# A change to a kernel

A Trainium2 kernel in raw Bass. Each change is traced through the code before it is run; then its result is given, and at the end why.

## The inputs

From the reference program:

~~~python
D_MODEL = 1024
BATCH = 1
SEQ = 256
DEPTH = 1
N_HEADS_ATTN = 8
HEAD_DIM = 64
ATTN_WIDTH = N_HEADS_ATTN * HEAD_DIM
IDX_HEADS = 8
IDX_DIM = 32
TOPK_MAX = 256
Q_BLOCK = 128
CONV_WIDTH = D_MODEL - ATTN_WIDTH
CONV_GROUPS = 8
CONV_K = 3
MIX_WIDTH = ATTN_WIDTH + CONV_WIDTH
ROPE_THETA = 500000.0
ROPE_DIM = HEAD_DIM // 4
D_FF = ((-(-8 * D_MODEL // 3)) + 255) // 256 * 256
DEEPNORM_ALPHA = (2.0 * DEPTH) ** 0.25
DEEPNORM_BETA = (8.0 * DEPTH) ** -0.25
EPS = 1e-5
NEG_INF = -1e30
IN_SPLITS = (ATTN_WIDTH, HEAD_DIM, HEAD_DIM, IDX_HEADS * IDX_DIM, IDX_DIM, IDX_HEADS,
             CONV_WIDTH, CONV_WIDTH, CONV_WIDTH)
IN_COLS = sum(IN_SPLITS)
DEPTH_2 = 2
N_MIXERS = 4
N_PER_MIXER = tuple((DEPTH_2 - m + N_MIXERS - 1) // N_MIXERS for m in range(N_MIXERS))
PLE_DIM = 256
ROPE_THETA_2 = 10000.0
EPS_2 = 1e-6
D_FF_2 = (-((-8 * D_MODEL) // 3) + 255) // 256 * 256
GLA_HEADS = 4
GLA_DK = D_MODEL // 2
GLA_DV = D_MODEL
GLA_HK = GLA_DK // GLA_HEADS
def setup_inputs(seed=0):
    out = dict(first_inputs(seed))
    for name, value in second_inputs(seed + 1).items():
        if name != "x":
            out[name + "_2"] = value
    return out
def setup_inputs(seed=0):
    import zlib
    import numpy as np
    out = dict(_drawn_inputs(seed))
    spreads = {}
    factors = {'ple_norm_2': 5.684,
     'gla_b_gate_f_2': 8.0,
     'gla_b_gate_b_2': 8.0,
     'diff_g_q_2': 3.644,
     'diff_g_k_2': 3.703,
     'diff_lam_q1_2': 2.864,
     'diff_lam_k1_2': 5.567,
     'diff_lam_k2_2': 6.176,
     'diff_g_sub_2': 2.796}
    for name, (base, spread) in spreads.items():
        noise = np.random.default_rng([zlib.crc32(name.encode()), seed]).standard_normal(out[name].shape)
        drawn = base * np.exp(spread * noise) if base else spread * noise
        out[name] = jnp.asarray(drawn.astype(out[name].dtype))
    for name, factor in factors.items():
        out[name] = (out[name] * factor).astype(out[name].dtype)
    return out
~~~

## The kernel

This version passes the check below. Parts that the changes do not touch are left out, as marked.

~~~python
from contextlib import ExitStack
import numpy as np
import concourse.bass as bass
from concourse import mybir
F32 = mybir.dt.float32
F32R = mybir.dt.float32r
ALU = mybir.AluOpType
ACT = mybir.ActivationFunctionType
AX = mybir.AxisListType.X
P = 128
T = 256
D = 1024
# ... lines 13 to 16 left out
HD = 64
# ... lines 18 to 27 left out
LAMBDA_INIT = 0.8 - 0.6 * float(np.exp(-0.3))
# ... lines 29 to 32 left out
ROWS_A = [("b_ada", 48), ("ln1_g", 8), ("ln1_b", 8), ("ln2_g", 8), ("ln2_b", 8),
          ("attn_norm_g", 4), ("conv_norm_g", 4), ("conv_w", 12)]
ROWS_B = [("norm_mix_2", 16), ("norm_ffn_2", 16), ("ple_norm_2", 16), ("gla_b_gate_f_2", 4),
# ... lines 36 to 38 left out
    at, n = {}, 0
    for name, k in rows:
        at[name] = n
        n += k
    return at, n
COL_A, NA = column_of(ROWS_A)
COL_B, NB = column_of(ROWS_B)
# ... lines 46 to 103 left out
    for ph in phases:
        ph.s0, ph.j0, ph.tile0, ph.used0 = len(slabs), used["split"] // 4, tile, used[ph.by]
        if ph.slot is None:
            ph.slot = 1 - slot
        ph.landed, ph.free = [], []
# ... lines 109 to 118 left out
    for n, ph in enumerate(phases):
        ph.next = next((q for q in phases[n + 1:] if q.split), None) if ph.ahead else None
# ... lines 121 to 149 left out
class Steps:
    def __init__(self, eng, own):
        self.eng, self.own, self.n = eng, own, {}
    def seen(self, sem, k=1):
        self.n[sem.name] = self.n.get(sem.name, 0) + k
    def next(self, sem, k=1):
        self.seen(sem, k)
        self.eng.wait_ge(sem, self.n[sem.name])
# ... lines 158 to 160 left out
    def did(self, ins, sem=None):
        sem = sem or self.own
        self.seen(sem)
        ins.then_inc(sem, 1)
    def link(self, ins, sem=None):
        self.did(ins, sem)
        self.again(sem)
class Banks:
# ... lines 169 to 173 left out
    def claim(self, b, sem):
        self.settle(b)
        self.n[sem.name] = self.n.get(sem.name, 0) + 1
        self.last[b.name] = (sem, self.n[sem.name])
        return self.n[sem.name]
# ... lines 179 to 181 left out
def build(nc, a, out, stop=None):
    ctx = ExitStack()
    with ctx:
# ... lines 185 to 188 left out
        place = {}
        def sb(name, words, dt=F32, at=None):
            o = taken[0] if at is None else at
            if at is None:
                taken[0] += (words + 7) // 8 * 8
            assert o + words <= ARENA, (name, o + words)
            place[name] = o
            return nc.alloc_sbuf_tensor_at(name, [P, words], dt, offset=BASE + 4 * o)
# ... lines 197 to 201 left out
        cols_a, cols_b = sb("cols_a", NA), sb("cols_b", NB)
        mod = sb("mod", 48)
        fold = sb("fold", 48)
        c_act = sb("c_act", 8)
        lam_in = sb("lam_in", 4 * HD)
        lam = sb("lam", 8)
# ... lines 208 to 218 left out
        p_hi, p_lo = sb("p_hi", 2 * 2 * T, F32R), sb("p_lo", 2 * 2 * T, F32R)
        mean = sb("mean", T)
        sq_sum = sb("sq_sum", T)
        rstd = sb("rstd", T + 2)
        work = sb("work", 2048)
        acthi, actlo = sb("acthi", FT * T, F32R), sb("actlo", FT * T, F32R)
        U = place["acthi"]
        xin, pin = sb("xin", 2048, at=place["work"]), sb("pin", 1024, at=U)
        rows_a, rows_b, rows_c = (sb(f"rows_{n}", P, at=U + 1024 + P * i) for i, n in enumerate("abc"))
        early = [sb(f"early{i}", SLAB, at=U + 1408 + SLAB * i) for i in range(2)]
        sq, pp = sb("sq", 2048, at=U), sb("pp", 2048, at=U + 4096)
        rope_in, rope_out = sb("rope_in", 2048, at=U), sb("rope_out", 2048, at=U + 2048)
        vtok = sb("vtok", 2 * 72, at=U + 4096)
        gc = sb("gc", 4 * T, at=U + 4352)
        upad = sb("upad", 4 * (T + 2), at=U + 5376)
        conv = sb("conv", 4 * T, at=U + 6408)
        mixed = sb("mixed", KT * T, at=U + 7432)
        relu = sb("relu", 2 * 384, at=U + 9480)
        score, kept = sb("score", 384, at=U + 10248), sb("kept", 384, at=U + 10632)
        mix_sq = sb("mix_sq", KT * T, at=U)
        W = place["work"]
# ... lines 240 to 244 left out
        g_q, g_k = sb("g_q", 1024, at=U), sb("g_k", 1024, at=U + 1024)
        g_o = sb("g_o", 2048, at=U)
        g_v, g_r = sb("g_v", 2048, at=U + 2048), sb("g_r", 2048, at=U + 4096)
        g_la = [sb(f"g_la{d}", 1024, at=U + 6144 + 1024 * d) for d in range(2)]
        g_b = [sb(f"g_b{d}", 1024, at=U + 8192 + 1024 * d) for d in range(2)]
        g_ke = [sb(f"g_ke{d}", 1024, at=W + 1024 * d) for d in range(2)]
        g_m, g_st = sb("g_m", 512, at=U + 10240), sb("g_st", 512, at=U + 10752)
        g_sq = sb("g_sq", 2048, at=U + 6144)
        g_rs = sb("g_rs", 1024, at=U + 8192)
        O = place["om"]
# ... lines 255 to 257 left out
        g_z = sb("g_z", T, at=place["mean"])
        d_q, d_k = sb("d_q", 2048, at=U), sb("d_k", 2048, at=U + 2048)
        d_v, d_o = sb("d_v", 2048, at=U + 4096), sb("d_o", 2048, at=U + 6144)
        d_p, d_pt = sb("d_p", 2048, at=U + 8192), sb("d_pt", 1024, at=U + 10240)
        d_sq, d_rs = sb("d_sq", 1024, at=U + 8192), sb("d_rs", 1024, at=U + 9216)
        d_t1, d_t2 = sb("d_t1", 512, at=U + 10240), sb("d_t2", 512, at=U + 10752)
        d_nsq = sb("d_nsq", 2048, at=U)
        o_tok = sb("o_tok", 2048, at=O)
        G = [ctx.enter_context(nc.psum_tensor(f"gemm{i}", [P, 512], F32)) for i in range(4)]
        X = [ctx.enter_context(nc.psum_tensor(f"aux{i}", [P, 512], F32)) for i in range(4)]
# ... lines 268 to 274 left out
        params_in, gates_in, const_in, x_in = sem("params_in"), sem("gates_in"), sem("const_in"), sem("x_in")
        set_zero = sem("set_zero")
# ... lines 277 to 279 left out
        tile_done = sem("tile_done")
        dve_read = sem("dve_read")
        act_step, dve_step, pool_step = sem("act_step"), sem("dve_step"), sem("pool_step")
        setup_t, c_ready_t, c_ready, p_in = sem("setup_t"), sem("c_ready_t"), sem("c_ready"), sem("p_in")
        lam_sum, lam_exp = sem("lam_sum"), sem("lam_exp")
# ... lines 285 to 289 left out
        rope_src, rope_cos, rot_done, rot_read, roped = (
            sem("rope_src"), sem("rope_cos"), sem("rot_done"), sem("rot_read"), sem("roped"))
        v_src, gc_ready, idx_done, relu_done, idx_acc = (
            sem("v_src"), sem("gc_ready"), sem("idx_done"), sem("relu_done"), sem("idx_acc"))
        mixed_ready, mod_done, mod_read = sem("mixed_ready"), sem("mod_done"), sem("mod_read")
# ... lines 295 to 319 left out
        def B(name, t=0, n=1):
            return cols_b[:, COL_B[name] + t:COL_B[name] + t + n]
        def tl(buf, t, n=1, w=T):
            if isinstance(t, int):
                return buf[:, t * w:(t + n) * w]
            return buf[:, bass.ds(t * w, n * w)]
# ... lines 326 to 328 left out
        def v3(ap, n):
            return ap.rearrange("p (r n) -> p r n", r=n)
        ident = C("ident")
# ... lines 332 to 368 left out
        sources = {
            **{f"ada{i}": columns(ada, 512 * i) for i in range(12)},
            "in_q": columns(w_in, 0), "in_idx": idx_slab, "in_v": v_slab,
# ... lines 372 to 403 left out
        def _(sp):
            sp.dma_start(rows_c[0:KT, :], a["c"][0].rearrange("(r n) -> r n", n=P)).then_inc(c_in, 16)
            sp.dma_start(ident, a["shape_constants"][:, 0:P]).then_inc(c_in, 16)
            for ph in PHASES:
                if not on(ph.name):
                    break
                if ph.by == "pool":
                    continue
                if not ph.ring:
                    i = int(ph.name[3:]) - 2
                    for dst, src in sources[ph.name](0, early[i]):
                        sp.dma_start(dst, src).then_inc(early_in[i], 16)
                    continue
                def load(at, ph=ph):
                    slot = (ph.slot + at.parity) % 2
                    if ph.free[0 if at.it is not None else at.i] is not None:
                        by = {f[0] for f in (ph.free[1:] if at.it is not None else [ph.free[at.i]])}
                        assert len(by) == 1
                        done = reader_done[by.pop()]
                        sp.wait_ge(done, at.of([f[1] if f else 0 for f in ph.free]))
                    for dst, src in sources[ph.name](at.i, slot):
                        sp.dma_start(dst, src).then_inc(landed[slot], 16)
                rounds(sp, ph, load)
                if ph.name == "ada1":
                    sp.wait_ge(params_in, 16 * (len(ROWS_A) + len(ROWS_B) + 4))
                    sp.dma_start(v3(xin[:, :], 2), a["x"][0].rearrange("(t p) n -> p t n", p=P)).then_inc(x_in, 16)
            if stop is None:
                for tt in range(TT):
                    sp.wait_ge(out_read, 2 * (tt + 1))
                    sp.dma_start(out[0, tt * P:(tt + 1) * P, :], tl(o_tok, tt, w=D)).then_inc(stored, 16)
                sp.wait_ge(stored, 16 * TT)
        @block.gpsimd
        def _(pool):
            me = Steps(pool, pool_step)
            me.did(pool.memset(ones[:, :], 1.0), set_zero)
            me.did(pool.memset(eps[:, 0:1], EPS1), set_zero)
            me.did(pool.memset(eps[:, 1:2], EPS2), set_zero)
            def rope_cosines(r):
                src, tiles, cos = ((2, (0, 1), "cos_q"), (4, (2, 3), "cos_q"), (8, (4, 7), None), (8, (5, 6), "cos_i"))[r]
                pool.wait_ge(rope_src, src)
                if r == 0:
                    pool.wait_ge(const_in, 16)
                if cos:
                    me.did(pool.tensor_tensor(v3(tl(rope_out, tiles[0], 2), 2), v3(tl(rope_in, tiles[0], 2), 2),
# ... lines 448 to 451 left out
            if on("in_q"):
                pool.wait_ge(res_in, 4)
                pool.wait_ge(mod_set, 1)
                for t in range(KT):
                    me.did(pool.tensor_scalar(tl(om, t), tl(res, t), mod[:, 8 + t:9 + t], mod[:, t:t + 1],
                                              ALU.mult, ALU.add), om_ready)
# ... lines 458 to 461 left out
            def sum_slab(i):
# ... lines 463 to 465 left out
                me.link(pool.tensor_tensor(w[:, 0:2048], w[:, 0:2048], w[:, 2048:4096], ALU.add))
                me.link(pool.tensor_tensor(w[:, 0:1024], w[:, 0:1024], w[:, 1024:2048], ALU.add))
                wait(pool, mod_done, half_free(i))
                pool.wait_ge(olo_ready, KT)
                me.did(pool.tensor_tensor(tl(macc, mod_half(i), w=512), w[:, 0:512], w[:, 512:1024], ALU.add), pool_summed)
# ... lines 471 to 481 left out
            def ffn(k):
                ph = PH[f"gate_up{k}"]
                n0 = FT * k
                def body(at):
                    for j in range(2):
# ... lines 487 to 492 left out
                        if not (isinstance(t, int) and t == 0):
                            wait(pool, acthi_ready, n)
                            pool.tensor_tensor(tl(actlo, t - 1), tl(prod, 1 - j), tl(acthi, t - 1).bitcast(F32),
                                               ALU.subtract).then_inc(actlo_ready, 1)
                rounds(pool, ph, body)
                wait(pool, acthi_ready, n0 + FT)
                pool.tensor_tensor(tl(actlo, FT - 1), tl(prod, 1), tl(acthi, FT - 1).bitcast(F32),
                                   ALU.subtract).then_inc(actlo_ready, 1)
            SQ_BEFORE = {"gla_z": 4 + 4 + 4, "gate_up1": GH, "gate_up2": 4}
            def skip_squares(name):
                me.seen(sq_ready, SQ_BEFORE[name])
            def sum_squares():
                me.next(sq_ready, 2)
                me.did(pool.tensor_tensor(sq_sum[:, :], tl(sq, 0), tl(sq, 1), ALU.add))
                for t in range(2, KT):
                    me.next(sq_ready)
                    me.again()
                    ins = pool.tensor_tensor(sq_sum[:, :], sq_sum[:, :], tl(sq, t), ALU.add)
# ... lines 511 to 519 left out
            def late_tiles(n):
                pool.wait_ge(sd_ready, (5, 6)[n])
                for t in (4, 6):
                    me.did(pool.tensor_tensor(v3(tl(res, t, 2), 2), v3(tl(res, t, 2), 2), bc(rstd[:, 0:T], 2),
# ... lines 524 to 527 left out
            if on("gla_z"):
# ... lines 529 to 532 left out
                for d in range(2):
                    me.link(pool.memset(seg[d][:, :], 1.0))
                    edge = 0 if d == 0 else CH - 1
                    me.did(pool.memset(v3(seg[d][:, :], 16)[:, :, edge:edge + 1], 0.0), seg_ready)
# ... lines 537 to 554 left out
            if on("diff_v"):
                for r in range(8):
# ... lines 557 to 560 left out
                    me.did(pool.tensor_tensor(v3(d_t1[:, :], 2), v3(tl(buf, t, 2), 2), bc(C("cos_d", T), 2),
# ... lines 562 to 565 left out
                ffn(2)
            if on("ple_proj2"):
                sum_squares()
                ple(2)
        @block.scalar
        def _(act):
            me = Steps(act, act_step)
            for rows, spec in ((rows_a, ROWS_A), (rows_b, ROWS_B)):
                n = 0
                for name, k in spec:
                    ap = a[name]
                    flat_ap = ap.rearrange(" ".join("abc"[:len(ap.shape)]) + " -> (" + " ".join("abc"[:len(ap.shape)]) + ")")
                    act.dma_start(rows[n:n + k, :], flat_ap.rearrange("(r n) -> r n", n=P)).then_inc(params_in, 16)
                    n += k
            for n, name in enumerate(("diff_lam_q1_2", "diff_lam_k1_2", "diff_lam_q2_2", "diff_lam_k2_2")):
                act.dma_start(lam_in[:, n * HD:(n + 1) * HD], a[name].to_broadcast([P, HD])).then_inc(params_in, 16)
            act.dma_start(wgate[0:RANK, :], a["gla_w_gate_f_2"][0]).then_inc(gates_in, 16)
            act.dma_start(wgate[32:32 + RANK, :], a["gla_w_gate_b_2"][0]).then_inc(gates_in, 16)
            act.wait_ge(c_ready_t, 1)
            me.did(act.activation(c_act[:, :], X[3][:, 48:56], ACT.Silu), c_ready)
            act.wait_ge(params_in, 16 * (len(ROWS_A) + len(ROWS_B) + 4))
            for n, bank in enumerate((X[0], X[1], X[2], G[1])):
                me.next(setup_t)
                me.did(act.activation(tl(res, n, w=512), bank[:, :], ACT.Copy), res_in)
            act.wait_ge(early_in[1], 16)
            act.dma_start(const[:, P:NC], a["shape_constants"][:, P:NC]).then_inc(const_in, 16)
            act.dma_start(pin[:, :].rearrange("p (l t n) -> p l t n", l=2, t=2),
                          a["p_2"].rearrange("l b (t p) n -> p l (b t) n", p=P)).then_inc(p_in, 16)
# ... lines 594 to 617 left out
            def root(bank, n, scale, e, dst, done=stat_done, ready=sd_ready):
                me.next(done)
                me.link(act.activation(dst, bank[:, 0:n], ACT.Ln, bias=eps[:, e:e + 1], scale=scale))
                me.did(act.activation(dst, dst, ACT.Exp, scale=-0.5), ready)
            def roots(pairs, scale, e, done=stat_done, ready=sd_ready):
# ... lines 623 to 626 left out
                for bank, dst in pairs:
                    me.did(act.activation(dst, dst, ACT.Exp, scale=-0.5), ready)
# ... lines 629 to 635 left out
            act.wait_ge(set_zero, 3)
            if on("in_q"):
                for q in range(4):
                    split(PH["in_q"], At(0), q)
                act.wait_ge(mod_set, 1)
                me.again(res_in)
                for t in range(KT):
# ... lines 643 to 650 stand in the diff
                    bank, n = bank_of(ph, at, t)
                    kw = {"scale": scale_of(t)} if scale_of else {}
                    me.did(act.activation(dst_of(at, t), bank[:, 0:n], ACT.Copy, **kw), sem_)
                return one
            def gemm(name, one=None, after=None):
                if not on(name):
                    return
                ph = PH[name]
                def body(at):
                    for t in range(ph.tiles):
                        for q in quarters(ph, t):
                            ahead(ph, at, q)
                        if one:
                            one(ph, at, t)
                        if after:
                            after(at, t)
                rounds(act, ph, body)
            def scale_by_c(i):
                ph = PH[f"ada{i}"]
                act.wait_ge(side_in, 16 * (POOL_SLABS.index(i) + 1))
                for k in range(KT):
                    w = raw[ph.slot][:, 512 * k:512 * (k + 1)]
# ... lines 673 to 678 stand in the diff
                scale_by_c(4)
            gemm("in_gc", evac(lambda at, t: tl(gc, t), gc_ready))
            if on("in_hc"):
# ... lines 682 to 692 left out
            if on("ada11"):
# ... lines 694 to 696 left out
                for i in range(NH + 1):
                    if i < NH:
                        me.next(max_ready)
                        for qt, (c0, n) in enumerate(((0, P), (P, 2 * P))):
                            ap = logit[:, 384 * (i % 2) + c0:384 * (i % 2) + c0 + n]
                            ins = act.activation(ap, ap, ACT.Exp, bias=neg_max[:, 2 * (i % 2) + qt:2 * (i % 2) + qt + 1],
# ... lines 703 to 729 left out
            def ffn(k):
# ... lines 731 to 736 left out
                def after(at, t):
# ... lines 738 to 743 left out
                    act.activation(tl(sg, j), tl(gt, j), ACT.Silu).then_inc(silu_done, 1)
# ... lines 745 to 757 left out
            if on("gla_v"):
                for d in range(2):
                    act.wait_ge(la_read, 2 * d + 2)
                    me.link(act.activation(g_b[d][:, :], g_la[d][:, :], ACT.Abs))
                    me.link(act.activation(g_b[d][:, :], g_b[d][:, :], ACT.Exp, scale=-1.0))
# ... lines 763 to 770 left out
            def gla_after(at, t):
                if at.i == 1 and t == 0:
                    for d in range(2):
                        me.next(b_ready)
                        me.did(act.activation(g_la[d][:, :], g_b[d][:, :], ACT.Exp, scale=1.0 / TAU), grow_ready)
                        me.did(act.activation(g_ke[d][:, :], g_b[d][:, :], ACT.Exp, scale=-1.0 / TAU), grow_ready)
                if at.i == 1 and t == 1:
                    for d in range(2):
                        me.next(dist_ready)
                        me.did(act.activation(g_b[d][:, :], g_b[d][:, :], ACT.Exp, scale=1.0 / TAU), fall_ready)
            gemm("gla_v", v_evac, gla_after)
            gemm("gla_r")
            if on("out1"):
                for d in range(2):
                    act.wait_ge(r_ready, 4 * (d + 1))
                    me.did(act.activation(tl(g_r, 4 * d, 4), tl(g_r, 4 * d, 4), ACT.Silu), r_act)
# ... lines 787 to 832 left out
            if on("out2"):
                for i in range(NH + 1):
                    if i < NH:
                        me.next(max_ready)
                        for c in range(2):
                            for qt in range(2):
# ... lines 839 to 841 left out
                                ins = act.activation(tl(d_p, 4 * (i % 2) + 2 * c + qt),
                                                     G[2 * (i % 2) + c][:, qt * T:(qt + 1) * T], ACT.Exp,
# ... lines 844 to 859 left out
        def _(dve):
            me = Steps(dve, dve_step)
            def low(ph, at, q):
# ... lines 863 to 865 left out
                dve.tensor_tensor(wlo[hslot][:, q * w:(q + 1) * w], raw[slot][:, q * w:(q + 1) * w],
                                  whi[hslot][:, q * w:(q + 1) * w].bitcast(F32), ALU.subtract).then_inc(lo_ready, 1)
            def gemm(name, one=None, after=None):
                if not on(name):
                    return
                ph = PH[name]
                def body(at):
                    for t in range(ph.tiles):
                        nxt = follow(ph, at)
                        if nxt is not None and on(nxt[0].name):
                            for q in quarters(ph, t):
                                low(*nxt, q)
                        if one:
                            wait(dve, tile_done, at.lin(ph.tile0 + t + 1, ph.tiles))
                            one(at, t, bank_of(ph, at, t)[0])
                        if after:
                            after(at, t)
                rounds(dve, ph, body)
            def prep(make, order=range(KT), free=None):
                if free:
                    wait(dve, tile_done, free)
                def rest(t):
                    me.next(ohi_ready)
                    me.did(dve.tensor_tensor(tl(olo, t), tl(om, t), tl(ohi, t).bitcast(F32), ALU.subtract), olo_ready)
# ... lines 890 to 896 left out
            def modulate(i):
# ... lines 898 to 905 left out
                me.link(dve.tensor_scalar(acc, src[:, 0:512], c_act[:, 0:1], None, ALU.mult))
                for k in range(1, KT - 1):
                    me.link(dve.scalar_tensor_tensor(acc, src[:, 512 * k:512 * (k + 1)], c_act[:, k:k + 1], acc,
                                                     ALU.mult, ALU.add))
                k = KT - 1
                me.did(dve.scalar_tensor_tensor(acc, src[:, 512 * k:512 * (k + 1)], c_act[:, k:k + 1], acc,
                                                ALU.mult, ALU.add), dve_summed)
            dve.wait_ge(set_zero, 3)
            dve.wait_ge(c_ready, 1)
            modulate(0)
            modulate(1)
            dve.wait_ge(setup_t, 5)
            me.seen(setup_t, 5)
            me.did(dve.tensor_copy(cols_b[:, :], G[0][:, P:P + NB]))
            me.did(dve.tensor_copy(cols_a[:, :], G[0][:, 0:NA]), dve_read)
            modulate(2)
            modulate(3)
            dve.wait_ge(mod_done, 4)
            me.again(dve_read)
            me.link(dve.tensor_tensor(mod[:, 0:16], X[3][:, 0:16], A("b_ada", 0, 16), ALU.add), mod_read)
            me.did(dve.tensor_scalar(mod[:, 8:16], mod[:, 8:16], 1.0, None, ALU.add), mod_set)
            if on("in_q"):
                for q in range(4):
                    low(PH["in_q"], At(0), q)
                for t in range(KT):
                    dve.wait_ge(om_ready, t + 1)
                    me.seen(om_ready)
# ... lines 933 to 952 stand in the diff
                if r == 2:
                    dve.tensor_tensor(tl(mixed, 4), bank[:, 0:T], C("sin_q", T), ALU.mult)
                    me.did(dve.tensor_tensor(tl(mixed, 7), bank[:, T:2 * T], C("sin_i", T), ALU.mult), rot_read)
                    pairs = ((4, 1), (7, 1))
                else:
                    t = (0, 2, None, 5)[r]
                    me.did(dve.tensor_tensor(v3(tl(mixed, t, 2), 2), v3(bank[:, :], 2),
                                             bc(C("sin_i" if r == 3 else "sin_q", T), 2), ALU.mult), rot_read)
                    pairs = ((t, 2),)
                me.next(rope_cos)
                me.again(rot_read)
                for t, n in pairs:
# ... lines 965 to 970 stand in the diff
                rope(1)
            gemm("in_v")
            if on("in_gc"):
# ... lines 974 to 976 left out
                me.link(dve.tensor_scalar(v3(vtok[:, :], 2)[:, :, 64:72], v3(vtok[:, :], 2)[:, :, 64:72],
# ... lines 978 to 980 left out
            if on("in_hc"):
                for h in range(IH):
                    me.next(relu_done)
                    for tt, c0, n in BLOCKS:
                        w = vtok[:, 72 * tt + 64 + h:72 * tt + 65 + h]
                        r = relu[:, 384 * (h % 2) + c0:384 * (h % 2) + c0 + n]
                        if h:
                            me.again(idx_acc, less=1)
                            me.did(dve.scalar_tensor_tensor(score[:, c0:c0 + n], r, w, score[:, c0:c0 + n],
                                                            ALU.mult, ALU.add), idx_acc)
                        else:
                            me.did(dve.tensor_scalar(score[:, c0:c0 + n], r, w, None, ALU.mult), idx_acc)
            def short_conv(at, t, bank):
                u = upad[:, (T + 2) * t:(T + 2) * (t + 1)]
                me.next(gc_ready)
                me.link(dve.tensor_tensor(u[:, 2:T + 2], bank[:, 0:T], tl(gc, t), ALU.mult), dve_read)
                me.link(dve.tensor_scalar(tl(conv, t), u[:, 0:T], A("conv_w", t), None, ALU.mult))
                for j in (1, 2):
                    me.link(dve.scalar_tensor_tensor(tl(conv, t), u[:, j:j + T], A("conv_w", 4 * j + t), tl(conv, t),
                                                     ALU.mult, ALU.add))
            gemm("in_hc", short_conv)
            if on("in_gb"):
                me.again(idx_acc)
                me.link(dve.tensor_tensor(kept[:, :], score[:, :], C("causal", 384), ALU.add))
# ... lines 1005 to 1012 left out
                me.link(dve.tensor_scalar(allow[:, :], kept[:, :], TAKEN / 1e3, NEG, ALU.is_gt, ALU.mult))
                me.did(dve.tensor_tensor(allow[:, :], allow[:, :], C("causal", 384), ALU.add))
# ... lines 1015 to 1023 left out
            if on("ada11"):
# ... lines 1025 to 1028 left out
                for i in range(NH + 2):
                    if i < NH:
# ... lines 1031 to 1034 left out
                        me.link(dve.scalar_tensor_tensor(lg, G[i % 2][:, 0:384], HD ** -0.5, allow[:, :],
                                                         ALU.mult, ALU.add), score_read)
                        for tt, c0, n in BLOCKS:
                            ins = dve.tensor_reduce(neg_max[:, 2 * (i % 2) + tt:2 * (i % 2) + tt + 1], lg[:, c0:c0 + n],
                                                    AX, ALU.max, negate=True)
# ... lines 1040 to 1042 left out
                    if 1 <= i <= NH:
                        me.next(exp_done)
                        s = (i - 1) % 2
                        me.link(dve.reciprocal(rsum[:, 2 * s:2 * s + 2], sums[:, 2 * s:2 * s + 2]))
# ... lines 1047 to 1054 left out
                me.link(dve.tensor_tensor(mod[:, 16:48], X[3][:, 16:48], A("b_ada", 16, 32), ALU.add), mod_read)
                me.link(dve.tensor_scalar(mod[:, 32:40], mod[:, 32:40], 1.0, None, ALU.add))
                me.did(dve.tensor_tensor(fold[:, 0:8], A("ln1_g", 0, 8), mod[:, 32:40], ALU.mult))
                me.link(dve.tensor_tensor(fold[:, 8:16], A("ln1_b", 0, 8), mod[:, 32:40], ALU.mult))
                me.did(dve.tensor_tensor(fold[:, 8:16], fold[:, 8:16], mod[:, 24:32], ALU.add))
                me.did(dve.tensor_scalar(fold[:, 16:24], A("ln1_g", 0, 8), ALPHA, None, ALU.mult))
                me.did(dve.tensor_scalar(fold[:, 24:32], A("ln1_b", 0, 8), ALPHA, None, ALU.mult))
                me.did(dve.tensor_tensor(fold[:, 32:40], A("ln2_g", 0, 8), B("norm_mix_2", 0, 8), ALU.mult))
                me.link(dve.tensor_tensor(fold[:, 40:48], A("ln2_b", 0, 8), B("norm_mix_2", 0, 8), ALU.mult))
# ... lines 1064 to 1068 left out
            def residual(gate=None):
                def one(at, t, bank):
                    m = at.lin(t, PH_tiles[0])
                    if gate is None:
                        ins = dve.tensor_tensor(tl(res, m), bank[:, 0:T], tl(res, m), ALU.add)
                    else:
                        g = mod[:, gate + m:gate + m + 1] if isinstance(m, int) else mod[:, bass.ds(m + gate, 1)]
                        ins = dve.scalar_tensor_tensor(tl(res, m), bank[:, 0:T], g, tl(res, m), ALU.mult, ALU.add)
                    ins.then_inc(dve_read, 1)
                return one
            PH_tiles = [4]
            def add_to_residual(name, gate=None):
                PH_tiles[0] = PH[name].tiles
                gemm(name, residual(gate))
                if on(name):
                    me.seen(dve_read, PH[name].tiles * PH[name].n)
            add_to_residual("out0", 16)
            def layer_norm(n):
                me.again(dve_read)
                me.next(mean_done)
                me.link(dve.tensor_scalar(mean[:, :], X[0][:, 0:T], 1.0 / D, None, ALU.mult), mean_ready)
                for t in range(0, KT, 2):
                    me.did(dve.tensor_tensor(v3(tl(res, t, 2), 2), v3(tl(res, t, 2), 2), bc(mean[:, :], 2),
                                             ALU.subtract), centered)
# ... lines 1093 to 1129 left out
            def ple(k):
# ... lines 1131 to 1135 left out
                def add(t):
# ... lines 1137 to 1276 left out
            if on("out2"):
                for i in range(NH + 2):
# ... lines 1279 to 1287 left out
                    if 1 <= i <= NH:
# ... lines 1289 to 1296 left out
                        for qt in range(2):
                            ins = dve.scalar_tensor_tensor(tl(d_p, s + qt), tl(d_p, s + 2 + qt),
                                                           rsum[:, s + 2 + qt:s + 3 + qt], tl(d_p, s + qt),
                                                           ALU.mult, ALU.add)
# ... lines 1301 to 1305 left out
                prep(group_make(d_o, d_nsq, lambda t: lam[:, 5:6]), free=PH["diff_v"].tile0 + 4)
            add_to_residual("out2")
            if on("gate_up2"):
                rms(lambda t: B("norm_ffn_2", KT + t), PH["out2"].tile0 + 8)
# ... lines 1310 to 1317 left out
        def _(pe):
# ... lines 1319 to 1329 left out
            def gemm(name, freed, shape="plain", olo_from=None, order=range(KT), after=None, before=None):
# ... lines 1331 to 1334 left out
                def body(at):
# ... lines 1336 to 1341 left out
                    for t in range(ph.tiles):
                        bank, n = bank_of(ph, at, t)
                        if shape == "gate_up":
                            by = gate_in if t % 2 == 0 else up_in
                            if first:
                                banks.claim(bank, by)
                            else:
                                wait(pe, by, at.lin(FT * int(name[-1]) + t // 2 - 1, 2))
                        elif shape == "down":
                            if first:
                                banks.claim(bank, freed)
# ... lines 1353 to 1356 left out
                        else:
                            banks.claim(bank, freed)
# ... lines 1359 to 1365 left out
                        layer = int(name[-1]) - 1 if shape == "ple" else 0
                        for n_, k in enumerate(ks):
                            if first and t == 0 and olo_from is not None:
                                pe.wait_ge(olo_ready, olo_from + n_ + 1)
# ... lines 1370 to 1374 left out
                            else:
                                src = {"down": (acthi, actlo), "ple": (p_hi, p_lo)}.get(shape, (ohi, olo))
                                mv = [tl(b, k + 2 * layer) for b in src]
# ... lines 1378 to 1398 left out
            def stats(tok=False):
                banks.claim(X[0], sd_ready)
                me.next(squares_summed)
                me.seen(sq_ready, KT)
# ... lines 1403 to 1407 left out
            def group_stats(groups, mat, buf, ready_banks):
                for n, g in enumerate(groups):
                    bank = ready_banks[n % len(ready_banks)]
                    banks.claim(bank, sd_ready)
                    me.next(sq_ready)
                    pe.matmul(bank[:, :], mat, tl(buf, 2 * g, 2), start=True, stop=True).then_inc(stat_done, 1)
            def modulation(i):
                ph = PH[f"ada{i}"]
                pe.wait_ge(pool_summed if i in POOL_SLABS else dve_summed, ph.used0 + 1)
                for m in range(4):
                    o = 512 * mod_half(i) + P * m
                    ins = pe.matmul(X[3][:, 4 * i + m:4 * i + m + 1], macc[:, o:o + P], ones[:, 0:1],
                                    start=True, stop=True, skip_group_check=True)
                ins.then_inc(mod_done, 1)
            pe.wait_ge(c_in, 32)
            banks.claim(X[3], c_ready)
            pe.transpose(X[3][:, 48:56], rows_c[0:KT, :], ident[0:KT, 0:KT]).then_inc(c_ready_t, 1)
            pe.wait_ge(x_in, 16)
            for n, bank in enumerate((X[0], X[1], X[2], G[1])):
                banks.claim(bank, res_in)
                for k in range(2):
                    for tt in range(TT):
                        ins = pe.transpose(bank[:, k * T + tt * P:k * T + (tt + 1) * P],
                                           tl(xin, tt, w=D)[:, (2 * n + k) * P:(2 * n + k + 1) * P], ident)
                ins.then_inc(setup_t, 1)
            pe.wait_ge(set_zero, 3)
            banks.claim(X[3], mod_read)
            pe.wait_ge(params_in, 16 * (len(ROWS_A) + len(ROWS_B) + 4))
            banks.claim(G[0], dve_read)
            pe.transpose(G[0][:, 0:NA], rows_a[0:NA, :], ident[0:NA, 0:NA])
# ... lines 1438 to 1455 stand in the diff
                banks.claim(bank, rot_read)
                pe.wait_ge(rope_src, (2, 4, 8, 8)[r])
                if r == 2:
# ... lines 1459 to 1472 left out
            if on("ada5"):
                modulation(4)
            if on("in_hc"):
                pe.wait_ge(roped, 4)
                for h in range(IH):
                    banks.claim(G[h % 4], relu_done)
# ... lines 1479 to 1483 left out
            gemm("in_hc", dve_read)
            if on("ada6"):
                modulation(5)
            gemm("in_gb", mixed_ready)
            if on("ada11"):
                group_stats((2, 3), C("blk"), mix_sq, X[0:2])
                def scores(i):
                    banks.claim(G[i % 2], score_read)
# ... lines 1492 to 1497 left out
                for i in range(NH + 2):
                    if i + 1 < NH:
                        scores(i + 1)
                    for n in MOD_TAKEN.get(i, ()):
                        modulation(n)
                    if 1 <= i <= NH:
                        bank, lg = G[2 + (i - 1) % 2], tl(logit, (i - 1) % 2, w=384)
                        banks.claim(bank, pt_ready)
                        me.next(prob_ready)
                        for n in range(3):
                            ins = pe.transpose(bank[:, n * P:(n + 1) * P], lg[:, n * P:(n + 1) * P], ident)
                        ins.then_inc(trans_done, 1)
                    if i >= 2:
                        h = i - 2
                        bank, pt = X[h // 2 % 2], tl(prob_t, h % 2, w=384)
                        if h % 2 == 0:
                            banks.claim(bank, mixed_ready)
# ... lines 1515 to 1523 left out
            def mean_sums(tiles):
                for t in tiles:
                    if t == 0:
                        banks.claim(X[0], mean_ready)
                    pe.wait_ge(dve_read, STREAM[0] + t + 1)
# ... lines 1529 to 1531 left out
            def layer_norm():
                mean_sums(range(KT - 1, KT))
                banks.claim(X[1], sd_ready)
# ... lines 1535 to 1542 left out
            STREAM = [banks.n[dve_read.name]]
            gemm("out0", dve_read, olo_from=8, order=(4, 5, 6, 7, 0, 1, 2, 3),
                 after=lambda at, t: mean_sums([4 * at.i + t - 1]) if 4 * at.i + t else None)
            def ffn(k, stat):
# ... lines 1547 to 1551 left out
                gemm(f"gate_up{k}", gate_in, shape="gate_up", olo_from=next_operand(), after=after)
                STREAM[0] = banks.n[dve_read.name]
# ... lines 1554 to 1556 left out
                gemm(f"down{k}", dve_read, shape="down", before=before,
                     after=lambda at, t: mean_sums([KT - 2]) if k == 0 and at.it is None and at.i == KT - 1 else None)
            def ple(k):
# ... lines 1560 to 1564 left out
                gemm(f"ple_gate{k}", ple_in, olo_from=start)
# ... lines 1566 to 1568 left out
            if on("gla_z"):
# ... lines 1570 to 1574 left out
                banks.claim(X[1], z_ready)
# ... lines 1576 to 1751 left out
~~~

## The check

Each version is built for the chip and then run in the instruction-level simulator with its race detector on. The run must end, and the outputs must be finite and agree with the reference within bounds. A version can fail by a data race, a semaphore race, a deadlock, NaN or inf, wrong values, a read of memory that it has not written, or a refusal by the build. The simulator fills memory that was never written with NaN and refuses most reads of bytes that still belong to an earlier tile.

## Change 1, to the kernel above

~~~diff
--- before.py
+++ after.py
@@ -643,8 +643,6 @@
                     me.did(act.activation(tl(ohi, t), tl(res, t), ACT.Identity, bias=mod[:, t:t + 1],
                                           scale=mod[:, 8 + t:9 + t]), ohi_ready)
                     me.seen(om_ready)
-            act.wait_ge(lam_sum, 1)
-            me.did(act.activation(lam[:, 2:4], lam[:, 0:2], ACT.Exp), lam_exp)
             def evac(dst_of, sem_, scale_of=None):
                 def one(ph, at, t):
                     wait(act, tile_done, at.lin(ph.tile0 + t + 1, ph.tiles))
@@ -673,6 +671,8 @@
                     ins = act.activation(w, w, ACT.Copy, scale=c_act[:, k:k + 1])
                 me.did(ins, scaled_by_c)
             gemm("in_q", evac(lambda at, t: tl(rope_in, t), rope_src))
+            act.wait_ge(lam_sum, 1)
+            me.did(act.activation(lam[:, 2:4], lam[:, 0:2], ACT.Exp), lam_exp)
             gemm("in_idx", evac(lambda at, t: tl(rope_in, (5, 6, 7, 4)[t]), rope_src))
             gemm("in_v", evac(lambda at, t: vtok[:, 72 * t:72 * t + 72], v_src))
             if on("ada4"):
@@ -933,20 +933,6 @@
                     me.next(ohi_ready)
                     me.did(dve.tensor_tensor(tl(olo, t), tl(om, t), tl(ohi, t).bitcast(F32), ALU.subtract), olo_ready)
             me.did(dve.tensor_scalar(res[:, :], res[:, :], ALPHA, None, ALU.mult))
-            for layer in range(2):
-                me.next(setup_t)
-                bank = G[2 + layer]
-                me.link(dve.tensor_copy(tl(p_hi, layer, w=512), bank[:, :]))
-                me.did(dve.tensor_tensor(tl(p_lo, layer, w=512), bank[:, :], tl(p_hi, layer, w=512).bitcast(F32),
-                                         ALU.subtract), dve_read)
-            me.did(dve.memset(v3(upad[:, :], 4)[:, :, 0:2], 0.0))
-            lam4 = lam_in[:, :].rearrange("p (e s n) -> p e s n", e=2, s=2)
-            me.link(dve.tensor_tensor(lam4[:, :, 0, :], lam4[:, :, 0, :], lam4[:, :, 1, :], ALU.mult))
-            me.did(dve.tensor_reduce(lam[:, 0:2], lam4[:, :, 0, :], AX, ALU.add), lam_sum)
-            me.next(lam_exp)
-            me.link(dve.tensor_tensor(lam[:, 4:5], lam[:, 3:4], lam[:, 2:3], ALU.subtract))
-            me.link(dve.tensor_scalar(lam[:, 4:5], lam[:, 4:5], -LAMBDA_INIT, None, ALU.add))
-            me.did(dve.tensor_scalar(lam[:, 5:6], B("diff_g_sub_2"), 1.0 - LAMBDA_INIT, None, ALU.mult))
             def rope(r):
                 bank = X[(0, 1, 2, 0)[r]]
                 me.next(rot_done)
@@ -965,6 +951,20 @@
                     ins = dve.tensor_tensor(tl(rope_out, t, n), tl(rope_out, t, n), tl(mixed, t, n), ALU.add)
                 me.did(ins, roped)
             gemm("in_q")
+            for layer in range(2):
+                me.next(setup_t)
+                bank = X[1 + layer]
+                me.link(dve.tensor_copy(tl(p_hi, layer, w=512), bank[:, :]))
+                me.did(dve.tensor_tensor(tl(p_lo, layer, w=512), bank[:, :], tl(p_hi, layer, w=512).bitcast(F32),
+                                         ALU.subtract), dve_read)
+            me.did(dve.memset(v3(upad[:, :], 4)[:, :, 0:2], 0.0))
+            lam4 = lam_in[:, :].rearrange("p (e s n) -> p e s n", e=2, s=2)
+            me.link(dve.tensor_tensor(lam4[:, :, 0, :], lam4[:, :, 0, :], lam4[:, :, 1, :], ALU.mult))
+            me.did(dve.tensor_reduce(lam[:, 0:2], lam4[:, :, 0, :], AX, ALU.add), lam_sum)
+            me.next(lam_exp)
+            me.link(dve.tensor_tensor(lam[:, 4:5], lam[:, 3:4], lam[:, 2:3], ALU.subtract))
+            me.link(dve.tensor_scalar(lam[:, 4:5], lam[:, 4:5], -LAMBDA_INIT, None, ALU.add))
+            me.did(dve.tensor_scalar(lam[:, 5:6], B("diff_g_sub_2"), 1.0 - LAMBDA_INIT, None, ALU.mult))
             gemm("in_idx")
             if on("in_v"):
                 rope(0)
@@ -1438,18 +1438,18 @@
             pe.transpose(G[0][:, P:P + NB], rows_b[0:NB, :], ident[0:NB, 0:NB]).then_inc(setup_t, 1)
             for i in range(4):
                 modulation(i)
+            banks.claim(X[3], mod_read)
+            gemm("in_q", rope_src, olo_from=0)
             pe.wait_ge(const_in, 16)
             pe.wait_ge(p_in, 16)
             for layer in range(2):
-                bank = G[2 + layer]
+                bank = X[1 + layer]
                 banks.claim(bank, dve_read)
                 for k in range(2):
                     for tt in range(TT):
                         o = layer * 512 + tt * 256 + k * P
                         ins = pe.transpose(bank[:, k * T + tt * P:k * T + (tt + 1) * P], pin[:, o:o + P], ident)
                 ins.then_inc(setup_t, 1)
-            banks.claim(X[3], mod_read)
-            gemm("in_q", rope_src, olo_from=0)
             gemm("in_idx", rope_src)
             def rotate(r):
                 bank = X[(0, 1, 2, 0)[r]]
~~~

### Trace

1. Hunks in order.
 - ACT: the `lam_sum` wait and the Exp into `lam[:, 2:4]` (`lam_exp`) move from before to after `gemm("in_q")`.
 - DVE: the block with `me.next(setup_t)` twice, `p_hi`/`p_lo`, the `upad` memset and the lambda chain moves after `gemm("in_q")`. Its bank changes from `G[2 + layer]` to `X[1 + layer]`.
 - PE: `banks.claim(X[3], mod_read)` and `gemm("in_q", ...)` now precede the waits on `const_in` and `p_in` and the eight transposes of `pin`, which target X[1] and X[2].

2. Semaphore `setup_t`. PE raises it four times for the x banks and once with G[0], then 6 and 7 for the two layers. DVE does `me.seen(setup_t, 5)`, so its two `next` calls wait for 6 and 7. ACT takes only 1 to 4. No other producer falls between, so the values match.

3. Semaphore `dve_read`. PE claims it for G[0] (1), then X[1] (2) and X[2] (3). `in_q` claims with `rope_src`, so it does not shift this count. DVE raises it once at `cols_a` and once per layer in the same order. This closes.

4. Is there a cycle? ACT finishes `in_q`, then waits for `lam_sum`. DVE finishes `in_q`, then needs `setup_t` 6 and 7. PE needs `const_in`, `p_in` and the earlier claims of X[1] and X[2], which are `res_in` evacuations that ACT does before `in_q`. Both DMAs are issued by ACT well before. DVE then raises `lam_sum`, ACT raises `lam_exp`, and DVE continues. The splits for `in_idx` are made inside the `in_q` rounds through `ahead` and `low`. No engine waits backwards.

5. Banks X[1] and X[2]. Previous use: the x transposes, read by ACT into `res`. `claim` starts with `settle(b)`, whose body is left out; its name and the recorded `(sem, count)` pair show the wait on `res_in`. Later, `rotate` claims `X[(0, 1, 2, 0)[r]]` through the same table, now recorded as `dve_read`. The banks hold 512 fp32 words, exactly 2 KiB.

6. SBUF addresses of the delayed reads. `pin = sb("pin", 1024, at=U)` covers words U to U+1024. `rope_in = sb("rope_in", 2048, at=U)` covers U to U+2048. With T = 256, `tl(rope_in, 0)` is U..U+256, `tl(rope_in, 1)` is U+256..U+512, and `tl(rope_in, 3)` is U+768..U+1024. The `in_q` projection is 512 wide, so four tiles of 128 rows, and ACT's evacuation is `tl(rope_in, t)` for t = 0..3. Those four tiles cover all of `pin`.

7. Does anything hold ACT's writes until PE has read `pin`? The evacuation waits with `wait(act, tile_done, ph.tile0 + t + 1)`. Before the change PE issued the `pin` transposes ahead of `in_q`; the Trainium skill's TensorE page says matmuls complete in program order, so `tile_done` covered those reads. Now the transposes follow all four tiles. Tile 0's `tile_done` lets ACT write U..U+256 while PE has not yet read it. Layer 0 reads o = 0, 256, 128, 384, and layer 1 reads o = 512 to 1023, so every transpose reads bytes that ACT overwrites.

8. Does PE at least wait for ACT? Its printed waits before the transposes are `const_in`, `p_in`, and the claims on X[1] and X[2], settled by old `res_in` increments. None names `rope_src`. So for at least the last tile the ACT write and the PE read have no order either way. Were the writes all to come first, `p_hi` and `p_lo` would hold q projections in place of `p_2`.

9. The DMA into `pin` has the same loss. ACT issues it with `p_in`, and only PE waits for it in the printed lines; formerly that wait stood ahead of every `in_q` tile. Now no printed wait orders the landing DMA before ACT's `rope_in` writes, although lines 594 to 617 are left out.

10. Remaining places. `upad` begins at U+5376 and is cleared later than before, yet still by DVE before `short_conv`, and the `me.link` right after the memset makes DVE wait in between. `lam_in` and `lam` have their own space. `cols_b` is written before `diff_g_sub_2` is read. `X[1]` read by both DVE layer operations has one PSUM input each. These are sound.

11. Weighing. The first fault met is the overlap of `rope_in` with `pin`: ACT writes and PE reads the same SBUF words with no semaphore between them, on every schedule. Wrong PLE values would follow, but the race detector should stop on the unordered accesses first. The forecast is a data race.

Verdict before the run: it fails with a data race (chance of passing: 3 in 100).

### Result

The version failed with a data race.

~~~text
RaceCondition: Single-core race (core 0)
WRITE(rope_in_93) without proper synchronization with prior op WRITE(pin_85) that updates p_in to 16, but this WRITE only waited on p_in >= 0. The prior op is SDMA packets on HWDGE queue of Activation (qActDynamicHW) engines 0,1,2,3,4,5,6,7,8,9,10,11,12,13,14,15 (#24 on engine 0).
Prior Instruction I-1203 : ACT DMACopy out=[dt.float32@pin_85_set:[[1024, 128], [256, 4], [1, 256]]] in=[dt.float32@in_p_2_set:[[256, 128], [32768, 4], [1, 256]]] queue=qActDynamicHW mode=Copy oob_is_err=True cce_op=AluOpType.bypass single_packet=False ant_dge_precooked=True  update:S[p_in]+=16
Current Instruction I-1223 : ACT Activation wait:S[tile_done]>=1 out=[dt.float32@rope_in_93_set:[[2048, 128], [1, 256]]] in=[dt.float32@gemm0_set:[[512, 128], [1, 256]], 0, 1, 0] func=ActivationFunctionType.Copy  update:S[rope_src]++1
~~~

## Trying a fix

Step 9 found this: the prior write is the `pin` DMA that raises `p_in` to 16; ACT's first `rope_in` evacuation waits only for `tile_done` 1. Step 7's late reads need curing too, so `pin` needs words that stay unused until its transposes end.

~~~diff
--- before.py
+++ after.py
@@ -224,5 +224,5 @@
         acthi, actlo = sb("acthi", FT * T, F32R), sb("actlo", FT * T, F32R)
         U = place["acthi"]
-        xin, pin = sb("xin", 2048, at=place["work"]), sb("pin", 1024, at=U)
+        xin, pin = sb("xin", 2048, at=place["work"]), sb("pin", 1024, at=U + 10240)
         rows_a, rows_b, rows_c = (sb(f"rows_{n}", P, at=U + 1024 + P * i) for i, n in enumerate("abc"))
         early = [sb(f"early{i}", SLAB, at=U + 1408 + SLAB * i) for i in range(2)]
~~~

At U + 10240 to U + 11264 `pin` misses `rope_in` and, likely, both early slabs. It shares words with `relu`, `score` and `kept`, written only after PE's later index matmuls, so `idx_done` and `relu_done` order those writes behind `p_in` and the transposes. The arena does not grow, and PE keeps its new order. The remaining risks are an unprinted buffer on those words and a hidden fault in the moved chains; a pass is likely. Chance of passing: 87 in 100.

The patched version passed the check.

The run confirms that `pin` at `U + 10240` clears the race; the patched version was not run on a chip. The patch cures the fault and adds no wait. PE's new order stays, and nothing of the change is given up. The forecast guessed at left-out lines for `SLAB`, for other buffers on those words and for ACT's wait on `idx_done`; the pass fits those guesses but does not print the lines.

## Why change 1 failed

The deciding rule is on the Trainium skill's DMA page: only the full completion increment shows that the data has landed, so issuing the DMA from ACT's own queue does not protect a later ACT write.

Before the change, PE's `pe.wait_ge(p_in, 16)` stood ahead of `gemm("in_q", ...)`, and `tile_done` passed that order on to ACT.

A chip could be harmed (not run): a late DMA could overwrite q, or PE could transpose q in place of `p_2`.

The trace in hindsight. The forecast of a data race was right. Step 9 reaches the reported pair, and steps 6 and 7 supply the overlap; their transpose offsets recount correctly.

Step 11 is false in ranking "ACT writes and PE reads" as "the first fault met"; the message names two writes, the DMA's and ACT's. That read hazard is real in the code, though the run stopped before showing it, and the patched version lacks it because `pin` has moved.

Step 5 rests on `settle`, whose body is left out. The first run stopped too early to test the later counts of steps 2 to 4; the patched version, which keeps the moved blocks, passed with them.

To carry over. When a wait and its reader move behind other work, list the buffers sharing the DMA target's addresses, and check that each later writer still inherits the DMA's full completion count and the end of the reads.
